# A change to a kernel

A Trainium2 kernel in raw Bass for eight cores. Each change is traced through the code before it is run; then its result is given, and at the end why.

## The inputs

From the reference program:

~~~python
D_MODEL = 1024
BATCH = 16
SEQ = 2048
DEPTH = 1
MEM_LEN = 256
EPS = 1e-6
ROPE_THETA = 10000.0
NEG = -1e30
ATT_HEAD_DIM = 64
ATT_SLOTS = 8
DIL_GROUPS = ((128, 1), (512, 4), (2048, 16))
N_GROUPS = 3
ATT_HEADS = ATT_SLOTS * N_GROUPS
ATT_QKV = ATT_HEADS * ATT_HEAD_DIM
ATT_OUT = ATT_SLOTS * ATT_HEAD_DIM
ML_HEADS = 4
ML_HEAD_DIM = 128
ML_WIDTH = ML_HEADS * ML_HEAD_DIM
ML_GATES = 4 * ML_HEADS
ML_CHUNK = 128
ML_CONV = 5
CX_HEADS = 4
CX_HEAD_DIM = 128
CX_WIDTH = CX_HEADS * CX_HEAD_DIM
N_BRANCH = 3
N_IN = 3 * ATT_QKV + 4 * ML_WIDTH + ML_GATES + CX_WIDTH + N_BRANCH * D_MODEL
D_FF = 2816
kernel_name = "hybrid_dilated_mlstm_memxattn_block"
def setup_inputs(seed: int = 0) -> dict:
    key = jax.random.key(seed)
    ks = iter(jax.random.split(key, 32))
    f32 = jnp.float32
    nrm = lambda shape, fan_in: jax.random.normal(next(ks), shape, f32) * (fan_in ** -0.5)
    gain = lambda shape: 1.0 + 0.02 * jax.random.normal(next(ks), shape, f32)
    small = lambda shape: 0.02 * jax.random.normal(next(ks), shape, f32)
    x = jax.random.normal(next(ks), (BATCH, SEQ, D_MODEL), f32)
    mem = jax.random.normal(next(ks), (BATCH, MEM_LEN, D_MODEL), f32)
    norm_ffn1 = gain((DEPTH, D_MODEL))
    w_ffn1_in = nrm((DEPTH, D_MODEL, 2 * D_FF), D_MODEL)
    w_ffn1_out = nrm((DEPTH, D_FF, D_MODEL), D_FF)
    norm_mix = gain((DEPTH, D_MODEL))
    norm_mem = gain((DEPTH, D_MODEL))
    w_in = nrm((DEPTH, D_MODEL, N_IN), D_MODEL)
    att_q_gain = gain((DEPTH, ATT_HEAD_DIM))
    att_k_gain = gain((DEPTH, ATT_HEAD_DIM))
    ml_conv_w = nrm((DEPTH, ML_CONV, 2 * ML_WIDTH), ML_CONV)
    ml_conv_b = small((DEPTH, 2 * ML_WIDTH))
    forget_offset = (jnp.array([0.0, 1.0, 0.0, 1.0], f32)[:, None]
                     * jnp.linspace(3.0, 6.0, ML_HEADS, dtype=f32)[None, :])
    ml_gate_b = (0.1 * jax.random.normal(next(ks), (DEPTH, 4, ML_HEADS), f32)
                 + forget_offset[None]).reshape(DEPTH, ML_GATES)
    ml_out_gain = gain((DEPTH, ML_WIDTH))
    cx_q_gain = gain((DEPTH, CX_HEAD_DIM))
    cx_k_gain = gain((DEPTH, CX_HEAD_DIM))
    w_mem_kv = nrm((DEPTH, D_MODEL, 2 * CX_WIDTH), D_MODEL)
    mix_gate_b = small((DEPTH, N_BRANCH * D_MODEL))
    w_br_att = nrm((DEPTH, ATT_OUT, D_MODEL), ATT_OUT)
    w_br_ml = nrm((DEPTH, ML_WIDTH, D_MODEL), ML_WIDTH)
    w_br_cx = nrm((DEPTH, CX_WIDTH, D_MODEL), CX_WIDTH)
    w_out = nrm((DEPTH, D_MODEL, D_MODEL), D_MODEL)
    norm_ffn2 = gain((DEPTH, D_MODEL))
    w_ffn2_in = nrm((DEPTH, D_MODEL, 2 * D_FF), D_MODEL)
    w_ffn2_out = nrm((DEPTH, D_FF, D_MODEL), D_FF)
    norm_final = gain((DEPTH, D_MODEL))
    return {"x": x, "mem": mem, "norm_ffn1": norm_ffn1, "w_ffn1_in": w_ffn1_in, "w_ffn1_out": w_ffn1_out,
            "norm_mix": norm_mix, "norm_mem": norm_mem, "w_in": w_in, "att_q_gain": att_q_gain,
            "att_k_gain": att_k_gain, "ml_conv_w": ml_conv_w, "ml_conv_b": ml_conv_b, "ml_gate_b": ml_gate_b,
            "ml_out_gain": ml_out_gain, "cx_q_gain": cx_q_gain, "cx_k_gain": cx_k_gain, "w_mem_kv": w_mem_kv,
            "mix_gate_b": mix_gate_b, "w_br_att": w_br_att, "w_br_ml": w_br_ml, "w_br_cx": w_br_cx,
            "w_out": w_out, "norm_ffn2": norm_ffn2, "w_ffn2_in": w_ffn2_in, "w_ffn2_out": w_ffn2_out,
            "norm_final": norm_final}
~~~

## The kernel

This version passes the check below. Parts that the changes do not touch are left out, as marked.

~~~python
import numpy as np
import concourse.bass as bass
import concourse.mybir as mybir
from concourse.bass_utils import run_bass_kernel_spmd
F32 = mybir.dt.float32
BF16 = mybir.dt.bfloat16
AF = mybir.ActivationFunctionType
ALU = mybir.AluOpType
AX = mybir.AxisListType
_WRITE_KEYS = ("out", "accum_out", "ap")
_DT_SIZE = {}
def _dsize(dt):
# ... lines 13 to 18 left out
def _regions(ap):
# ... lines 20 to 23 left out
        nm = ap.tensor.name
# ... lines 25 to 35 left out
    nm = ap.tensor.name
# ... lines 37 to 47 left out
    return [(nm, p0, p0 + pcnt, q * es, (q + ext) * es) for q in starts]
def _overlap(a, b):
# ... lines 50 to 56 stand in the diff
        self.kwargs = kwargs
        self.deps = {}
# ... lines 59 to 61 left out
        self.dma = dma
# ... lines 63 to 66 left out
        self.rt = 0.0
# ... lines 68 to 72 left out
        def f(**kwargs):
            return self._s._add(self._k, name, kwargs)
# ... lines 75 to 112 left out
class Sched:
    ENGS = ("pe", "act", "dve", "pool", "sp")
    def __init__(self, nc, n_sp=24, n_pool=12):
        self.nc = nc
        self.recs = []
        self.tr = {}
        self.bank = {}
        self.nslots = {"sp": n_sp, "pool": n_pool}
        self.pe = _Proxy(self, "pe")
        self.act = _Proxy(self, "act")
# ... lines 123 to 131 stand in the diff
    def _cost(self, rec):
        k = rec.kwargs
        e = rec.eng
        rec.aset = None
        if rec.dma:
            o = k["out"]
            nb = o.shape[0] * _free(o) * max(_dsize(o.dtype), _dsize(k["in_"].dtype)) if str(o.space) != "DRAM" else k["in_"].shape[0] * _free(k["in_"]) * _dsize(k["in_"].dtype)
            rec.cost = 550.0 if e == "pool" else 100.0
            rec.lat = 2000.0
            return nb
        if e == "pe":
            if rec.name == "transpose":
                n = _free(k["in_"])
                n = 128
                f4 = k["in_"].dtype == F32
# ... lines 147 to 156 stand in the diff
                c = 4 * n / 2.4 + 10
            rec.cost = c
            rec.lat = 300.0
# ... lines 160 to 179 left out
        tens = [v for v in ins]
# ... lines 181 to 183 left out
        if e == "dve":
            rate = 1.0
            if not psum:
                if len(tens) == 2:
                    if rec.name == "tensor_tensor" and all16:
                        rate = 2.0
                elif rec.name in ("tensor_copy", "tensor_scalar"):
# ... lines 191 to 200 stand in the diff
        rec = _Rec(key, name, kwargs, dma)
        rec.seq = len(self.recs)
        rec.prio = rec.seq + self.bias
        self.recs.append(rec)
# ... lines 205 to 215 left out
        rec.know = self._cost(rec)
# ... lines 217 to 270 left out
        rec.deps = list(deps.values())
        return rec
    def schedule(self):
        recs = self.recs
# ... lines 275 to 278 left out
        ready = {e: [] for e in self.ENGS}
        future = {e: [] for e in self.ENGS}
        avail = {e: 0.0 for e in self.ENGS}
# ... lines 282 to 287 stand in the diff
        left = len(recs)
        nxt = 0
        done = bytearray(len(recs))
# ... lines 291 to 308 stand in the diff
            r = None
            if e == "act" and cur_set is not None and re_[0][2].aset not in (None, cur_set):
                lim = re_[0][0] + self.act_win
                cand = [x for x in re_ if x[0] <= lim and x[2].aset in (None, cur_set)]
# ... lines 313 to 324 left out
            end = s + cost
            r.start = s
            avail[e] = end
            busy[e] += cost
            if r.dma:
                dma_free = max(dma_free, s) + r.know / 180.0
# ... lines 331 to 338 stand in the diff
                t = end if (e == "pe" and x.eng == "pe") else fin
                if x.rt < t:
                    x.rt = t
                x.nd -= 1
                if x.nd == 0:
                    _push(future[x.eng], (x.rt, x.seq, x))
# ... lines 345 to 347 left out
    def emit(self, sems):
        engsem = sems
        allr = sorted(self.recs, key=lambda r: r.pos)
        last = {}
# ... lines 352 to 377 left out
        for r in allr:
# ... lines 379 to 412 left out
            waits[r.seq] = [(sk, v) for sk, (v, d) in need.items()]
        def replay(key, eng):
            for rec in self.q[key]:
                for sk, v in waits[rec.seq]:
                    eng.wait_ge(engsem[sk], v)
# ... lines 418 to 422 left out
            if key == "sp":
                for slot, r in self.dma_last.items():
                    eng.wait_ge(engsem[slot], r.dval)
                for e in ("pe", "act", "dve", "pool"):
                    if tot[e]:
                        eng.wait_ge(engsem[e], tot[e])
# ... lines 429 to 456 left out
D = 1024
SEQ = 2048
DFF = 2816
NIN = 10256
MEMLEN = 256
NCORES = 8
EPS = 1e-6
# ... lines 464 to 466 left out
V_NF1, V_NMIX, V_NF2, V_NFIN, V_NMEM = 0, 8, 16, 24, 32
V_GQ, V_GK = 40, 41
V_CW = 42
V_CB = 82
V_MLG = 90
V_CXQ, V_CXK = 94, 95
V_GB = 96
# ... lines 474 to 487 left out
    A, B = a[:, None], a[None, :]
# ... lines 489 to 499 left out
    m2 = []
    for w in range(4):
        bq = 32 * w + np.arange(32)[None, :]
# ... lines 503 to 561 left out
        self.top = 0
    def alloc(self, nbytes, align=64):
        off = (self.top + align - 1) // align * align
        self.top = off + nbytes
        assert self.top <= self.cap, ("arena overflow", self.top, self.cap)
        return off
    def view(self, off, dt, shape, p0=0, p1=128):
        es = _dsize(dt)
        n = 1
        for s in shape:
            n *= s
        nb = n * es
        assert off % 4 == 0 and nb % 4 == 0
        ap = self.t[p0:p1, off // 4:(off + nb) // 4]
        if es != 4:
            ap = ap.bitcast(dt)
        if len(shape) > 1:
            names = ["a%d" % i for i in range(len(shape))]
            ap = ap.rearrange("p (%s) -> p %s" % (" ".join(names), " ".join(names)),
                              **{nm: s for nm, s in zip(names, shape)})
        return ap
    def new(self, dt, shape, p0=0, p1=128):
        n = 1
        for s in shape:
            n *= s
        off = self.alloc(n * _dsize(dt))
        return self.view(off, dt, shape, p0, p1)
class Rot:
    def __init__(self, items):
        self.items = list(items)
        self.i = 0
    def next(self):
        v = self.items[self.i % len(self.items)]
        self.i += 1
        return v
# ... lines 597 to 602 left out
def build(nseq=2):
    from contextlib import ExitStack
    nc = bass.Bass("TRN2", target_bir_lowering=False)
    def dr(name, shape, kind="ExternalInput", dt=F32):
        return nc.dram_tensor(name, list(shape), dt, kind=kind).ap()
    x_d = dr("x", [nseq, 4, 128, 8, 512])
    mem_d = dr("mem", [nseq, MEMLEN, D])
# ... lines 610 to 612 left out
    wst_d = dr("wst", [60, 128, 8, 128])
# ... lines 614 to 616 left out
    wck_d = dr("wck", [4, 128, 8, 128])
    wcv_d = dr("wcv", [128, 8, 512])
    wbr_d = dr("wbr", [3, 8, 128, 4, 128])
    wout_d = dr("wout", [8, 128, 8, 128])
    vecs_d = dr("vecs", [128, NV])
    cmat_d = dr("cmat", [128, 4, 128])
# ... lines 623 to 629 stand in the diff
    with ExitStack() as st:
        arena_t = st.enter_context(nc.sbuf_tensor("arena", [128, ARENA_BYTES // 4], F32))
        ps = st.enter_context(nc.psum_tensor("ps", [128, 8, 512], F32))
        A = Arena(arena_t, ARENA_BYTES)
        S = Sched(nc)
        def bank(b, n=512, p0=0, p1=128):
            return ps[p0:p1, b, 0:n]
        def banks(b0, nb, p0=0, p1=128):
            return ps[p0:p1, b0:b0 + nb, :].rearrange("p a b -> p (a b)")
# ... lines 639 to 642 left out
        cmat = A.new(F32, [4, 128])
        amask = A.new(BF16, [3584])
        dvec = A.new(F32, [8])
        S.dma(out=vecs, in_=vecs_d)
        S.dma(out=cbf, in_=cbf_d, queue="pool")
        ident_f = cmat[:, 0, :]
        tri_le_f, tri_ge_f, ones_f = cmat[:, 1, :], cmat[:, 2, :], cmat[:, 3, :]
        ident_b, ones_b, blk_b, tri_le_b, tri_ge_b, psw_b = (cbf[:, i, :] for i in range(6))
        xoff = A.alloc(65536)
        xT = A.view(xoff, F32, [4, 8, 512])
        hT = A.new(BF16, [8, SEQ])
        base = A.top
        def vcol(c, n=1):
            return vecs[:, c:c + n]
        flip = [0]
        def evac(out, in_):
            flip[0] ^= 1
            if flip[0]:
                S.act.activation(out=out, in_=in_, func=AF.Copy)
# ... lines 662 to 672 stand in the diff
        nr1 = Rot([A.view(noff[0] + 6144 + i * 2048, F32, [512]) for i in range(2)])
        nrs = Rot([A.view(noff[0] + 10240 + i * 2048, F32, [512]) for i in range(2)])
        A.cap = noff[0]
        RR, RX, RN = (base, noff[0]), (xoff, xoff + 65536), (noff[0], ARENA_BYTES)
        def regions(*rs):
            cur = [list(r) for r in rs]
            def new(dt, shape):
                nb = _dsize(dt)
                for q in shape:
                    nb *= q
                for r in cur:
                    o = (r[0] + 63) // 64 * 64
                    if o + nb <= r[1]:
                        r[0] = o + nb
                        return A.view(o, dt, shape)
                raise AssertionError(("region full", cur, nb))
            return new
        def interleave(*lists):
            n = [len(x) for x in lists]
            pos = [0] * len(lists)
            while True:
                best = None
                for i, x in enumerate(lists):
                    if pos[i] < n[i]:
                        f = (pos[i] + 0.5) / n[i]
                        if best is None or f < best[0]:
                            best = (f, i)
                if best is None:
                    return
                i = best[1]
                lists[i][pos[i]]()
                pos[i] += 1
# ... lines 705 to 719 left out
        def norm_tb(gcol, tb):
            rstd = rstd_of(tb)
            for kc in range(8):
                S.dve.scalar_tensor_tensor(out=hT[:, kc, tb * 512:(tb + 1) * 512], in0=xT[:, tb, kc, :],
                                           scalar=vcol(gcol + kc), in1=rstd, op0=ALU.mult, op1=ALU.mult)
        def final_tb(b, tb):
            rstd = rstd_of(tb)
            for kc in range(8):
                xs_ = xT[:, tb, kc, :]
                S.dve.scalar_tensor_tensor(out=xs_, in0=xs_, scalar=vcol(V_NFIN + kc), in1=rstd, op0=ALU.mult, op1=ALU.mult)
                if kc % 2 == 1:
                    S.dma(out=out_d[b, tb, :, kc - 1:kc + 1, :], in_=xT[:, tb, kc - 1:kc + 1, :])
# ... lines 732 to 764 stand in the diff
                                    start=(jj == 0), stop=(jj == 10))
                    xs = xT[:, tb, d, :]
                    S.dve.scalar_tensor_tensor(out=xs, in0=bank(bk), scalar=0.5, in1=xs, op0=ALU.mult, op1=ALU.add)
                if half == 0:
                    for d in range(8):
                        w2 = w2rot.next()
# ... lines 771 to 773 left out
                else:
                    for d in range(8):
                        S.dma(out=w2all[d], in_=wb_d[d, :, 11:22, :], queue="pool")
                    for tb in range(4):
                        for d in range(8):
                            outmm(w2all[d], d, tb, OB.next())
                        post_tb(tb)
# ... lines 781 to 873 stand in the diff
                                       identity=ident_b)
                    for q in range(4):
# ... lines 876 to 905 stand in the diff
                if tb == 0:
                    w = wrot.next()
                    S.dma(out=w, in_=wst_d[32 + hd], queue="pool")
                    hold["w"] = w
                w = hold["w"]
                braw = PR_.next()
# ... lines 912 to 914 left out
                sq = sqr.next()
                S.act.activation(out=sq, in_=bank(braw), func=AF.Square)
                hold[i] = {"braw": braw, "sq": sq}
            def s2(i):
# ... lines 919 to 925 stand in the diff
                S.dve.scalar_tensor_tensor(out=cq, in0=bank(h_["braw"]), scalar=dvec[:, 1:2], in1=rstd_,
                                           op0=ALU.mult, op1=ALU.mult)
                h_["cq"] = cq
            def s3(i):
                hd, tb = its[i]
# ... lines 931 to 937 left out
            def s4(i):
                hd, tb = its[i]
                h_ = hold.pop(i)
                pt = h_["pt"]
                bn, bd = PC.next(), PC.next()
                for kt in range(2):
                    S.pe.matmul(out=bank(bn), lhsT=cv[:, kt, hd * 128:(hd + 1) * 128], rhs=pt[:, kt, :],
# ... lines 945 to 954 stand in the diff
                def st_(step=step):
                    if step < n_it:
# ... lines 957 to 959 left out
                    if 0 <= step - 2 < n_it:
                        s3(step - 2)
# ... lines 962 to 970 stand in the diff
                if s_ == 1:
                    new = regions(RX)
                q_ = [new(BF16, [SEQ]) for _ in range(3)]
                k_ = [new(BF16, [2, SEQ]) for _ in range(3)]
                v_ = [new(BF16, [16, 192]) for _ in range(3)]
                sets.append((q_, k_, v_))
                if s_ == 0:
                    wrot = Rot([new(BF16, [8, 128]) for _ in range(3)])
                    rope = new(F32, [2, SEQ])
                    ptr = Rot([new(BF16, [512]) for _ in range(6)])
                else:
                    kstr = Rot([new(BF16, [SEQ]) for _ in range(2)])
                    ytr = Rot([new(BF16, [512]) for _ in range(2)])
# ... lines 984 to 992 stand in the diff
                    S.dve.memset(ap=k_[g][64:128, 0, :].bitcast(F32), constant=0.0)
                    S.dve.memset(ap=k_[g][0:64, 1, :].bitcast(F32), constant=0.0)
                    S.dve.memset(ap=v_[g][:, :, 64:128], constant=1.0)
# ... lines 996 to 999 left out
            def proj_steps(p):
                q_, k_, v_ = sets[p % 2]
# ... lines 1002 to 1069 left out
            def core_steps(p):
# ... lines 1071 to 1126 left out
                def pv(i):
# ... lines 1128 to 1132 left out
                    for ka, qv, col, n, va, of in ents:
                        S.pe.matmul(out=of(bk), lhsT=va, rhs=pt[:, col:col + n], start=ctx["first"], stop=False,
                                    skip_group_check=True)
                        ctx["first"] = False
                    if fin is not None:
                        w_, sl = fin
                        a0, d0 = (0, 64) if sl == 0 else (64, 0)
# ... lines 1140 to 1148 stand in the diff
                    def st_(i=i):
                        if i < n:
                            qk(i)
                        if 0 <= i - 2 < n:
# ... lines 1153 to 1167 stand in the diff
            def tok_ap(kc, g, tile):
                if g == 0:
                    return hT[:, kc, tile * 128:(tile + 1) * 128]
                if g == 1:
                    c, u = divmod(tile, 4)
                    return res_view(hT[:, kc, :], 4)[:, c, u * 128:(u + 1) * 128]
                return res_view(hT[:, kc, :], 16)[:, tile, :]
# ... lines 1175 to 1189 stand in the diff
            nr = regions(RR, RN)
            wmif = nx(BF16, [8, 16])
# ... lines 1192 to 1316 left out
            def stage2(hd):
# ... lines 1318 to 1419 left out
                for t4 in range(4):
                    steps.append(lambda t4=t4: fin(t4))
                return steps
            s1 = stage1(0)
            for f in s1[:4]:
                f()
# ... lines 1426 to 1461 stand in the diff
    return nc
_CACHE = {}
# ... lines 1464 to 1484 left out
~~~

## The check

Each version is built for the chip and then run in the instruction-level simulator with its race detector on. The run must end, and the outputs must be finite and agree with the reference within bounds. A version can fail by a data race, a semaphore race, a deadlock, NaN or inf, wrong values, a read of memory that it has not written, or a refusal by the build. The simulator fills memory that was never written with NaN and refuses most reads of bytes that still belong to an earlier tile.

## Change 1, to the kernel above

~~~diff
--- before.py
+++ after.py
@@ -50,7 +50,7 @@
     return a[1] < b[2] and b[1] < a[2] and a[3] < b[4] and b[3] < a[4]
 class _Rec:
     __slots__ = ("eng", "name", "kwargs", "deps", "succ", "nd", "inc", "dma", "dsem", "dval", "seq", "cnt", "pre",
-                 "cost", "lat", "aset", "prio", "rt", "know", "pos", "start")
+                 "cost", "lat", "aset", "prio", "rt", "know", "pos", "start", "fin")
     def __init__(self, eng, name, kwargs, dma):
         self.eng = eng
         self.name = name
@@ -123,9 +123,12 @@
         self.dve = _Proxy(self, "dve")
         self.pool = _Proxy(self, "pool")
         self.bias = 0
-        self.window = 6000
+        self.shared = 0.0
+        self.look = 1000
     def dma(self, out, in_, queue="sp", after=None):
         rec = self._add(queue, "dma_start", dict(out=out, in_=in_), dma=True)
+        if str(out.space) == "DRAM":
+            rec.prio -= self.bias + 1000
         if after is not None and after not in rec.deps:
             rec.deps.append(after)
         return rec
@@ -147,10 +150,12 @@
             else:
                 n = _free(k["rhs"])
                 f4 = k["rhs"].dtype == F32
-            c = max(n / 2.4 + 4.0, 30.0)
+            c = max(n / 2.4 + 3.0, 26.0)
             if rec.name != "transpose":
-                if k["rhs"].ap[-1][0] > 1 or k["out"].ap[-1][0] > 1:
+                if k["rhs"].ap[-1][0] > 1:
                     c *= 2
+                if k["out"].ap[-1][0] > 1:
+                    c = c * 1.6 if n > 32 else 30.0
                 if k["lhsT"].ap[-1][0] > 1:
                     c = max(c, 112.0)
             if f4:
@@ -191,10 +196,12 @@
                     rate = 4.0 if all16 else 2.0
             rec.cost = (nin / rate + 150.0) / 0.96
             if len(tens) == 2 and not psum:
-                rec.cost *= 1.1
+                rec.cost = rec.cost * 1.1 + self.shared
             rec.lat = 180.0
         else:
             rec.cost = 200.0 + nin * 2.05 if len(tens) == 2 else 200.0 + nin * 1.0
+            if any(v.ap[-1][0] > 1 for v in tens):
+                rec.cost += 500.0
             rec.lat = 200.0
         return 0
     def _add(self, key, name, kwargs, dma=False):
@@ -282,6 +289,8 @@
         self.q = {e: [] for e in self.ENGS}
         cur_set = None
         dma_free = 0.0
+        prog = 0
+        now = 0.0
         for r in recs:
             if r.nd == 0:
                 _push(future[r.eng], (0.0, r.seq, r))
@@ -291,18 +300,31 @@
         order = 0
         busy = {e: 0.0 for e in self.ENGS}
         while left:
-            best = None
+            best = late = None
             for e in self.ENGS:
                 if ready[e]:
                     s = avail[e]
+                    t = ready[e][0]
+                    if t[2].dma and min(t[0], t[2].seq) > prog + self.look:
+                        if late is None or t[0] < late[2]:
+                            late = (s, e, t[0])
+                        if not future[e]:
+                            continue
+                        s = max(s, future[e][0][0])
+                        if future[e][0][2].dma and min(future[e][0][2].prio, future[e][0][2].seq) > prog + self.look:
+                            continue
                 elif future[e]:
                     s = max(avail[e], future[e][0][0])
                 else:
                     continue
                 if best is None or s < best[0]:
                     best = (s, e)
+            if best is None:
+                best = (max(now, late[0]), late[1])
+            now = max(now, best[0])
             s, e = best
             fe, re_ = future[e], ready[e]
+            avail[e] = s
             while fe and fe[0][0] <= s:
                 _, sq, r = _pop(fe)
                 _push(re_, (r.prio, sq, r))
@@ -331,8 +353,11 @@
                 fin = max(end, dma_free) + r.lat
             else:
                 fin = end + r.lat
+            r.fin = fin
             r.pos = order
             order += 1
+            if e == "pe" and r.prio == r.seq and r.seq > prog:
+                prog = r.seq
             self.q[e].append(r)
             left -= 1
             for x in r.succ:
@@ -623,7 +648,7 @@
     cbf_d = dr("cbf", [128, 6, 128])
     amask_d = dr("amask", [128, 3584])
     rope_d = dr("rope", [128, 2, SEQ])
-    ysp_d = [[dr("scr_y%d_%d" % (bi, p), [128, SEQ], kind="Internal", dt=BF16) for p in range(4)] for bi in range(2)]
+    ysp_d = [[dr("scr_y%d_%d" % (bi, p), [128, SEQ], kind="Internal", dt=BF16) for p in range(4)] for bi in range(3)]
     xsp_d = [dr("scr_x%d" % tb, [128, 8, 512], kind="Internal") for tb in range(4)]
     vsp_d = [dr("scr_v%d" % g, [128, 8, 16, 64], kind="Internal", dt=BF16) for g in range(3)]
     ARENA_BYTES = 212480
@@ -662,11 +687,10 @@
             else:
                 S.dve.tensor_copy(out=out, in_=in_)
         xl = []
-        def load_x(b):
-            for tb in range(4):
-                for k2 in range(4):
-                    r_ = S.dma(out=xT[:, tb, 2 * k2:2 * k2 + 2, :], in_=x_d[b, tb, :, 2 * k2:2 * k2 + 2, :])
-                xl.append(r_)
+        def load_x(b, tb, paced=False):
+            for k2 in range(4):
+                xl.append(S.dma(out=xT[:, tb, 2 * k2:2 * k2 + 2, :], in_=x_d[b, tb, :, 2 * k2:2 * k2 + 2, :],
+                                after=xl[-3] if paced and len(xl) > 3 else None))
         NT = 16384
         noff = [ARENA_BYTES - NT]
         nsq = Rot([A.view(noff[0] + i * 1024, BF16, [512]) for i in range(6)])
@@ -732,33 +756,59 @@
         def ffn(wa_d, wb_d, post_tb, first=False):
             m = A.top
             act = A.new(BF16, [11, SEQ])
-            woff = A.alloc(7 * 4096)
-            wrot = Rot([A.view(woff + i * 4096, BF16, [2, 8, 128]) for i in range(7)])
+            woff = A.alloc(9 * 4096)
+            wv = [A.view(woff + i * 4096, BF16, [2, 8, 128]) for i in range(9)]
+            wrot = Rot([wv[i] for i in (7, 8, 6, 5, 0, 1, 2, 3, 4)])
             w2all = [A.view(woff + d * 2816, BF16, [11, 128]) for d in range(8)]
-            w2rot = Rot([A.new(BF16, [11, 128]) for _ in range(2)])
+            w2rot = Rot([A.view(woff + 28672 + i * 2816, BF16, [11, 128]) for i in range(2)])
             sgrot = Rot([A.new(BF16, [1024]) for _ in range(2)])
             setflip = 0
             OB = Rot(list(range(7)))
+            def up(jj, wb, c0, nb, b0, b1):
+                for n in range(nb):
+                    for gu, bb in ((0, b0), (1, b1)):
+                        for kc in range(8):
+                            S.pe.matmul(out=bank(bb + n), lhsT=wb[:, gu, kc, :], rhs=hT[:, kc, c0 + n * 512:c0 + (n + 1) * 512],
+                                        start=(kc == 0), stop=(kc == 7))
+                sg = sgrot.next()[:, 0:nb * 512]
+                S.act.activation(out=sg, in_=banks(b0, nb), func=AF.Silu)
+                S.dve.tensor_tensor(out=act[:, jj, c0:c0 + nb * 512], in0=banks(b1, nb), in1=sg, op=ALU.mult)
+            j0 = 0
+            if first:
+                j0 = 7
+                wbs = {}
+                have = []
+                seq_ = ["x0", "w0", "w1", "x1", "w2", "w3", "x2", "w4", "w5", "x3", "w6"]
+                BP = Rot([0, 2, 4])
+                for it in seq_:
+                    i = int(it[1])
+                    if it[0] == "x":
+                        load_x(0, i, True)
+                        S.bias = -200
+                        norm_tb(V_NF1, i)
+                        S.bias = 0
+                        have.append(i)
+                        todo = [(i, q) for q in sorted(wbs)]
+                    else:
+                        wb = wrot.next()
+                        xl.append(S.dma(out=wb[:, 0], in_=wa_d[i], queue="pool", after=xl[-3]))
+                        xl.append(S.dma(out=wb[:, 1], in_=wa_d[22 + i], queue="pool", after=xl[-3]))
+                        wbs[i] = wb
+                        todo = [(q, i) for q in have]
+                    for tb, q in todo:
+                        bb = BP.next()
+                        up(q, wbs[q], tb * 512, 1, bb, bb + 1)
             for half in range(2):
                 for jj in range(11):
                     j = half * 11 + jj
+                    if j < j0:
+                        continue
                     wb = wrot.next()
-                    aft = xl[min(j, 3)] if first and j < 7 else None
-                    S.dma(out=wb[:, 0], in_=wa_d[j], queue="pool", after=aft)
-                    S.dma(out=wb[:, 1], in_=wa_d[22 + j], queue="pool", after=aft)
+                    S.dma(out=wb[:, 0], in_=wa_d[j], queue="pool")
+                    S.dma(out=wb[:, 1], in_=wa_d[22 + j], queue="pool")
                     for th in range(2):
-                        b0 = 4 * setflip
+                        up(jj, wb, th * 1024, 2, 4 * setflip, 4 * setflip + 2)
                         setflip ^= 1
-                        for n in range(2):
-                            for gu in range(2):
-                                t0 = th * 1024 + n * 512
-                                for kc in range(8):
-                                    S.pe.matmul(out=bank(b0 + gu * 2 + n), lhsT=wb[:, gu, kc, :],
-                                                rhs=hT[:, kc, t0:t0 + 512], start=(kc == 0), stop=(kc == 7))
-                        sg = sgrot.next()
-                        S.act.activation(out=sg, in_=banks(b0, 2), func=AF.Silu)
-                        S.dve.tensor_tensor(out=act[:, jj, th * 1024:(th + 1) * 1024], in0=banks(b0 + 2, 2),
-                                            in1=sg, op=ALU.mult)
                 def outmm(w2, d, tb, bk):
                     for jj in range(11):
                         S.pe.matmul(out=bank(bk), lhsT=w2[:, jj, :], rhs=act[:, jj, tb * 512:(tb + 1) * 512],
@@ -781,93 +831,120 @@
             A.top = m
         P2 = Rot([0, 2])
         P1 = Rot([4, 5, 6, 7])
-        def merge_out(ycx, post_tb):
-            m = A.top
-            yh = [A.new(BF16, [4, 1024]) for _ in range(2)]
-            cT = A.new(BF16, [8, 1024])
-            wo = [A.new(BF16, [8, 128]) for _ in range(8)]
-            wbr = Rot([A.new(BF16, [4, 128]) for _ in range(3)])
-            wgr = Rot([A.new(BF16, [8, 128]) for _ in range(3)])
-            grot = Rot([A.new(F32, [512]) for _ in range(2)])
-            trot = Rot([A.new(F32, [512]) for _ in range(3)])
-            PR = Rot([0, 2, 4])
+        nm = regions(RN)
+        ya3 = nm(BF16, [SEQ])
+        yc01 = nm(BF16, [4, 1024])
+        RN2 = (RN[0] + 12288, RN[1])
+        def merge_out(post_tb):
+            new = regions(RR)
+            ym01 = new(BF16, [4, 1024])
+            ya2 = new(BF16, [SEQ])
+            cT = new(BF16, [8, SEQ])
+            wgr = Rot([new(BF16, [8, 128]) for _ in range(5)])
+            wbr = Rot([new(BF16, [4, 128]) for _ in range(5)])
+            grot = Rot([new(F32, [512]) for _ in range(4)])
+            wo = [new(BF16, [8, 128]) for _ in range(8)]
+            newx = regions((RX[0] + 32768, RX[1]))
+            ym23, yc23 = newx(BF16, [4, 1024]), newx(BF16, [4, 1024])
+            newx = regions((RX[0] + 55296, RX[1]))
+            ya0, ya1 = newx(BF16, [SEQ]), newx(BF16, [SEQ])
+            ya = [ya0, ya1, ya2, ya3]
+            yp = {1: [ym01, ym23], 2: [yc01, yc23]}
+            PR = Rot([4, 6, 0, 2])
             OB = Rot([6, 0, 1, 2, 3, 4, 5])
-            for th in range(2):
-                for bi in range(2):
-                    for p in range(4):
-                        S.dma(out=yh[bi][:, p, :], in_=ysp_d[bi][p][:, th * 1024:(th + 1) * 1024])
-                for d in range(8):
-                    wbs, wgs = [], []
-                    for bi in range(3):
-                        wb = wbr.next()
-                        S.dma(out=wb, in_=wbr_d[bi, d], queue="pool")
-                        wbs.append(wb)
-                        wg = wgr.next()
-                        S.dma(out=wg, in_=wst_d[36 + bi * 8 + d], queue="pool")
-                        wgs.append(wg)
-                    if d >= 4 and th == 0:
-                        for q in (2 * d - 8, 2 * d - 7):
-                            S.dma(out=wo[q], in_=wout_d[q], queue="pool")
-                    for n in range(2):
-                        t0 = th * 1024 + n * 512
-                        prods = []
-                        for bi in range(3):
-                            b0 = PR.next()
-                            for kc in range(8):
-                                S.pe.matmul(out=bank(b0 + 1), lhsT=wgs[bi][:, kc, :], rhs=hT[:, kc, t0:t0 + 512],
-                                            start=(kc == 0), stop=(kc == 7))
-                            for kc in range(4):
-                                rhs = ycx[:, kc, t0:t0 + 512] if bi == 2 else yh[bi][:, kc, n * 512:(n + 1) * 512]
-                                S.pe.matmul(out=bank(b0), lhsT=wbs[bi][:, kc, :], rhs=rhs, start=(kc == 0), stop=(kc == 3))
-                            g = grot.next()
-                            S.act.activation(out=g, in_=bank(b0 + 1), func=AF.Sigmoid, bias=vcol(V_GB + bi * 8 + d), scale=1.0)
-                            t_ = trot.next()
-                            S.dve.tensor_tensor(out=t_, in0=bank(b0), in1=g, op=ALU.mult)
-                            prods.append(t_)
-                        S.dve.tensor_tensor(out=prods[0], in0=prods[0], in1=prods[1], op=ALU.add)
-                        S.dve.tensor_tensor(out=cT[:, d, n * 512:(n + 1) * 512], in0=prods[0], in1=prods[2], op=ALU.add)
-                for n in range(2):
-                    tb = th * 2 + n
-                    for d2 in range(8):
-                        bk = OB.next()
+            def load_yp(bi, hf):
+                for p in range(4):
+                    S.dma(out=yp[bi][hf][:, p, :], in_=ysp_d[bi][p][:, hf * 1024:(hf + 1) * 1024])
+            def yv(bi, kc, n):
+                if bi == 0:
+                    return ya[kc][:, n * 512:(n + 1) * 512]
+                return yp[bi][n // 2][:, kc, (n % 2) * 512:(n % 2 + 1) * 512]
+            BO = (1, 2, 0)
+            load_yp(1, 0)
+            load_yp(2, 0)
+            for q in range(3):
+                S.dma(out=ya[q], in_=ysp_d[0][q])
+            for d in range(8):
+                wbs, wgs = [], []
+                for bi in BO:
+                    wg = wgr.next()
+                    S.dma(out=wg, in_=wst_d[36 + bi * 8 + d], queue="pool")
+                    wgs.append(wg)
+                    wb = wbr.next()
+                    S.dma(out=wb, in_=wbr_d[bi, d], queue="pool")
+                    wbs.append(wb)
+                S.dma(out=wo[d], in_=wout_d[d], queue="pool")
+                if d == 0:
+                    load_yp(1, 1)
+                    load_yp(2, 1)
+                if 2 <= d < 6:
+                    lastmm = [r for r in S.recs[-60:] if r.eng == "pe"][-1]
+                    for q in (2 * d - 4, 2 * d - 3):
+                        S.dma(out=xT[:, q // 4, 2 * (q % 4):2 * (q % 4) + 2], in_=xsp_d[q // 4][:, 2 * (q % 4):2 * (q % 4) + 2],
+                              after=lastmm)
+                for n in range(4):
+                    t0 = n * 512
+                    prods = []
+                    for bq, bi in enumerate(BO):
+                        b0 = PR.next()
                         for kc in range(8):
-                            S.pe.matmul(out=bank(bk), lhsT=wo[d2][:, kc, :], rhs=cT[:, kc, n * 512:(n + 1) * 512],
+                            S.pe.matmul(out=bank(b0 + 1), lhsT=wgs[bq][:, kc, :], rhs=hT[:, kc, t0:t0 + 512],
                                         start=(kc == 0), stop=(kc == 7))
-                        xs = xT[:, tb, d2, :]
-                        S.dve.tensor_tensor(out=xs, in0=bank(bk), in1=xs, op=ALU.add)
-                    post_tb(tb)
-            A.top = m
+                        for kc in range(4):
+                            S.pe.matmul(out=bank(b0), lhsT=wbs[bq][:, kc, :], rhs=yv(bi, kc, n), start=(kc == 0), stop=(kc == 3))
+                        g = grot.next()
+                        S.act.activation(out=g, in_=bank(b0 + 1), func=AF.Sigmoid, bias=vcol(V_GB + bi * 8 + d), scale=1.0)
+                        S.dve.tensor_tensor(out=g, in0=bank(b0), in1=g, op=ALU.mult)
+                        prods.append(g)
+                        if bq == 1:
+                            S.dve.tensor_tensor(out=prods[0], in0=prods[0], in1=prods[1], op=ALU.add)
+                    S.dve.tensor_tensor(out=cT[:, d, n * 512:(n + 1) * 512], in0=prods[0], in1=prods[2], op=ALU.add)
+            for tb in (2, 3):
+                for k2 in range(4):
+                    S.dma(out=xT[:, tb, 2 * k2:2 * k2 + 2], in_=xsp_d[tb][:, 2 * k2:2 * k2 + 2])
+            for tb in range(4):
+                for d2 in range(8):
+                    bk = OB.next()
+                    for kc in range(8):
+                        S.pe.matmul(out=bank(bk), lhsT=wo[d2][:, kc, :], rhs=cT[:, kc, tb * 512:(tb + 1) * 512],
+                                    start=(kc == 0), stop=(kc == 7))
+                    xs = xT[:, tb, d2, :]
+                    S.dve.tensor_tensor(out=xs, in0=bank(bk), in1=xs, op=ALU.add)
+                post_tb(tb)
         def cross_branch(b):
-            m = A.top
-            yT = A.new(BF16, [4, SEQ])
-            m2 = A.top
-            memt = A.new(F32, [2, D])
-            memn = A.new(BF16, [2, D])
-            junk = A.new(BF16, [D])
-            memnT = A.new(BF16, [8, 256])
-            ckT = A.new(BF16, [4, 256])
-            cv = A.new(BF16, [2, 512])
-            ssm = A.new(F32, [4])
-            wcv = A.new(BF16, [8, 512])
-            wrot = Rot([A.new(BF16, [8, 128]) for _ in range(2)])
-            sqr = Rot([A.new(BF16, [512]) for _ in range(2)])
-            r1 = A.new(F32, [512])
-            rstd = A.new(F32, [512])
-            cqr = Rot([A.new(BF16, [512]) for _ in range(2)])
-            ptr = Rot([A.new(BF16, [2, 512]) for _ in range(2)])
-            rinv = A.new(F32, [512])
-            S.dve.memset(ap=ssm, constant=0.0)
-            S.dma(out=wcv, in_=wcv_d, queue="pool")
-            for kt in range(2):
-                S.dma(out=memt[:, kt, :], in_=mem_d[b, kt * 128:(kt + 1) * 128, :])
-            for kt in range(2):
+            nw, nz = regions((RX[0], RX[0] + 20480)), regions((RX[0] + 25088, RX[0] + 55296))
+            nv, ny = regions((RX[0] + 20480, RX[0] + 24576)), regions((RX[0] + 63488, RX[1]))
+            memt = nz(F32, [2, D])
+            wcv = nz(BF16, [8, 512])
+            memn = nz(BF16, [2, D])
+            memnT = nz(BF16, [8, 256])
+            ckT = nz(BF16, [4, 256])
+            cv = nz(BF16, [2, 512])
+            ssm = nz(F32, [4])
+            junk = memnT.rearrange("p a b -> p (a b)")[:, 0:D]
+            wrot = Rot([nv(BF16, [8, 128]) for _ in range(2)])
+            sqp = Rot([nz(BF16, [256]) for _ in range(2)])
+            sqr = Rot([nw(BF16, [512]) for _ in range(2)])
+            cqr = Rot([nw(BF16, [512]) for _ in range(2)])
+            ptr = Rot([nw(BF16, [2, 512]) for _ in range(2)])
+            ytr = Rot([nw(BF16, [512]) for _ in range(2)])
+            r1r = Rot([nw(F32, [512]) for _ in range(4)])
+            r1 = ny(F32, [256])
+            rstd = ny(F32, [256])
+            PX = Rot([0, 1])
+            def pa():
+                S.dve.memset(ap=ssm, constant=0.0)
+                S.dma(out=wcv, in_=wcv_d, queue="pool")
+                for kt in range(2):
+                    S.dma(out=memt[:, kt, :], in_=mem_d[b, kt * 128:(kt + 1) * 128, :])
+            def pb(kt):
                 S.act.activation(out=junk, in_=memt[:, kt, :], func=AF.Square, accum_out=ssm[:, kt:kt + 1])
                 S.act.activation(out=ssm[:, 2 + kt:3 + kt], in_=ssm[:, kt:kt + 1], func=AF.Ln, bias=EPS, scale=1.0 / D)
                 S.act.activation(out=ssm[:, 2 + kt:3 + kt], in_=ssm[:, 2 + kt:3 + kt], func=AF.Exp, scale=-0.5)
                 S.dve.tensor_scalar(out=memn[:, kt, :], in0=memt[:, kt, :], scalar1=ssm[:, 2 + kt:3 + kt], scalar2=None,
                                     op0=ALU.mult)
                 for hb in range(2):
-                    bk = P1.next()
+                    bk = PX.next()
                     for q in range(4):
                         kc = hb * 4 + q
                         S.pe.transpose(out=bankb(bk)[:, q * 128:(q + 1) * 128], in_=memn[:, kt, kc * 128:(kc + 1) * 128],
@@ -876,30 +953,29 @@
                         kc = hb * 4 + q
                         S.act.activation(out=memnT[:, kc, kt * 128:(kt + 1) * 128], in_=bankb(bk)[:, q * 128:(q + 1) * 128],
                                          func=AF.Copy, scale=vcol(V_NMEM + kc))
-            for hd in range(4):
+            def pc(hd):
                 w = wrot.next()
                 S.dma(out=w, in_=wck_d[hd], queue="pool")
-                braw, bss = P1.next(), P1.next()
+                braw, bss = PX.next(), PX.next()
                 for kc in range(8):
                     S.pe.matmul(out=bank(braw, 256), lhsT=w[:, kc, :], rhs=memnT[:, kc, :], start=(kc == 0), stop=(kc == 7))
-                sq = sqr.next()
-                S.act.activation(out=sq[:, 0:256], in_=bank(braw, 256), func=AF.Square)
-                S.pe.matmul(out=bank(bss, 256), lhsT=ones_b, rhs=sq[:, 0:256], start=True, stop=True)
-                S.act.activation(out=r1[:, 0:256], in_=bank(bss, 256), func=AF.Ln, bias=EPS, scale=1.0 / 128)
-                S.act.activation(out=rstd[:, 0:256], in_=r1[:, 0:256], func=AF.Exp, scale=-0.5)
-                S.dve.scalar_tensor_tensor(out=ckT[:, hd, :], in0=bank(braw, 256), scalar=vcol(V_CXK), in1=rstd[:, 0:256],
+                sq = sqp.next()
+                S.act.activation(out=sq, in_=bank(braw, 256), func=AF.Square)
+                S.pe.matmul(out=bank(bss, 256), lhsT=ones_b, rhs=sq, start=True, stop=True)
+                S.act.activation(out=r1, in_=bank(bss, 256), func=AF.Ln, bias=EPS, scale=1.0 / 128)
+                S.act.activation(out=rstd, in_=r1, func=AF.Exp, scale=-0.5)
+                S.dve.scalar_tensor_tensor(out=ckT[:, hd, :], in0=bank(braw, 256), scalar=vcol(V_CXK), in1=rstd,
                                            op0=ALU.mult, op1=ALU.mult)
-            for kt in range(2):
-                bk = P1.next()
+            def pd(kt):
+                bk = PX.next()
                 for kc in range(8):
                     S.pe.matmul(out=bank(bk), lhsT=memnT[:, kc, kt * 128:(kt + 1) * 128], rhs=wcv[:, kc, :],
                                 start=(kc == 0), stop=(kc == 7))
                 evac(cv[:, kt, :], bank(bk))
+            prep = [pa] + [lambda kt=kt: pb(kt) for kt in range(2)] + [lambda hd=hd: pc(hd) for hd in range(4)]
+            prep += [lambda kt=kt: pd(kt) for kt in range(2)]
             its = [(hd, tb) for hd in range(4) for tb in range(4)]
-            PR_, PC = Rot([4, 5]), Rot([6, 7])
-            r1r = Rot([r1, A.new(F32, [512])])
-            rstdr = Rot([rstd, A.new(F32, [512])])
-            rinvr = Rot([rinv, A.new(F32, [512])])
+            PR_, PC = Rot([0, 1]), Rot([2, 3])
             hold = {}
             def s1(i):
                 hd, tb = its[i]
@@ -919,7 +995,8 @@
                 h_ = hold[i]
                 bss = PC.next()
                 S.pe.matmul(out=bank(bss), lhsT=ones_b, rhs=h_["sq"], start=True, stop=True)
-                r1_, rstd_ = r1r.next(), rstdr.next()
+                r1_ = r1r.next()
+                rstd_ = r1_
                 S.act.activation(out=r1_, in_=bank(bss), func=AF.Ln, bias=EPS, scale=1.0 / 128)
                 S.act.activation(out=rstd_, in_=r1_, func=AF.Exp, scale=-0.5)
                 cq = cqr.next()
@@ -945,10 +1022,13 @@
                                 start=(kt == 0), stop=(kt == 1))
                 for kt in range(2):
                     S.pe.matmul(out=bank(bd), lhsT=ones_b, rhs=pt[:, kt, :], start=(kt == 0), stop=(kt == 1))
-                r1_, rinv_ = r1r.next(), rinvr.next()
+                r1_ = r1r.next()
+                rinv_ = r1_
                 S.act.activation(out=r1_, in_=bank(bd), func=AF.Ln)
                 S.act.activation(out=rinv_, in_=r1_, func=AF.Exp, scale=-1.0)
-                S.dve.tensor_tensor(out=yT[:, hd, tb * 512:(tb + 1) * 512], in0=bank(bn), in1=rinv_, op=ALU.mult)
+                yt = ytr.next()
+                S.dve.tensor_tensor(out=yt, in0=bank(bn), in1=rinv_, op=ALU.mult)
+                S.dma(out=ysp_d[2][hd][:, tb * 512:(tb + 1) * 512], in_=yt)
             n_it = len(its)
             steps = []
             for step in range(n_it + 3):
@@ -962,9 +1042,8 @@
                     if 0 <= step - 3 < n_it:
                         s4(step - 3)
                 steps.append(st_)
-            A.top = m2
-            return yT, m, steps
-        def attention_branch(b, vstage_only=False):
+            return prep, steps
+        def attention_branch(b, cxs):
             new = regions(RR)
             sets = []
             for s_ in range(2):
@@ -984,9 +1063,10 @@
             new = regions(RN)
             sqr = Rot([new(BF16, [512]) for _ in range(2)])
             rgr = Rot([new(BF16, [512]) for _ in range(2)])
-            r1r = Rot([new(F32, [512]) for _ in range(2)])
             t1r = Rot([new(F32, [512]) for _ in range(2)])
             t2r = Rot([new(F32, [512]) for _ in range(2)])
+            r1r = Rot([new(F32, [512]) for _ in range(2)])
+            S.shared = 300.0
             S.dma(out=rope, in_=rope_d)
             for q_, k_, v_ in sets:
                 for g in range(3):
@@ -1140,9 +1220,10 @@
                         r1 = r1r.next()
                         S.act.activation(out=r1[a0:a0 + 64, :], in_=ps[d0:d0 + 64, bk, :], func=AF.Ln)
                         S.act.activation(out=r1[a0:a0 + 64, :], in_=r1[a0:a0 + 64, :], func=AF.Exp, scale=-1.0)
-                        yt = ytr.next()
+                        yt = ytr.next() if p < 3 else ya3[:, w_ * 512:(w_ + 1) * 512]
                         S.dve.tensor_tensor(out=yt[a0:a0 + 64, :], in0=ps[a0:a0 + 64, bk, :], in1=r1[a0:a0 + 64, :], op=ALU.mult)
-                        S.dma(out=ysp_d[0][p][a0:a0 + 64, w_ * 512:(w_ + 1) * 512], in_=yt[a0:a0 + 64, :])
+                        if p < 3:
+                            S.dma(out=ysp_d[0][p][a0:a0 + 64, w_ * 512:(w_ + 1) * 512], in_=yt[a0:a0 + 64, :])
                 n = len(units)
                 steps = []
                 for i in range(n + 2):
@@ -1153,15 +1234,14 @@
                             pv(i - 2)
                     steps.append(st_)
                 return steps
-            for f in proj_steps(0):
-                f()
+            interleave(proj_steps(0), cxs)
             for p in range(3):
                 interleave(core_steps(p), proj_steps(p + 1))
             return core_steps(3)
         def v_stage():
             new = regions(RX)
             vw = Rot([new(BF16, [8, 512]) for _ in range(2)])
-            vst = Rot([new(BF16, [8, 4, 64]) for _ in range(2)])
+            vst = Rot([new(BF16, [8, 2, 64]) for _ in range(2)])
             VB = Rot([6, 7])
             def res_view(ap2d, r):
                 return ap2d.rearrange("p (i r) -> p r i", r=r)
@@ -1175,15 +1255,15 @@
             for g in range(3):
                 w = vw.next()
                 S.dma(out=w, in_=wav_d[g], queue="pool")
-                for t4 in range(4):
+                for t4 in range(8):
                     v = vst.next()
-                    for ti in range(4):
+                    for ti in range(2):
                         bk = VB.next()
                         for kc in range(8):
-                            S.pe.matmul(out=bank(bk), lhsT=tok_ap(kc, g, t4 * 4 + ti), rhs=w[:, kc, :],
+                            S.pe.matmul(out=bank(bk), lhsT=tok_ap(kc, g, t4 * 2 + ti), rhs=w[:, kc, :],
                                         start=(kc == 0), stop=(kc == 7))
                         evac(v[:, :, ti, :], bank(bk).rearrange("p (s d) -> p s d", s=8))
-                    S.dma(out=vsp_d[g][:, :, t4 * 4:(t4 + 1) * 4, :], in_=v)
+                    S.dma(out=vsp_d[g][:, :, t4 * 2:(t4 + 1) * 2, :], in_=v)
         LNA = float(-0.5 * np.log(128.0))
         def mlstm_branch(b):
             nx = regions((RX[0] + 24576, RX[1]))
@@ -1426,36 +1506,35 @@
             gates()
             for f in s1[4:]:
                 f()
+            prep, cxs = cross_branch(b)
             for hd in range(4):
-                interleave(stage2(hd), stage1(hd + 1) if hd < 3 else [])
+                interleave(stage2(hd), stage1(hd + 1) if hd < 3 else prep)
+            return cxs
         S.dve.tensor_scalar(out=dvec[:, 0:1], in0=vecs[:, V_GQ:V_GQ + 1], scalar1=0.125, scalar2=None, op0=ALU.mult)
         S.dve.tensor_scalar(out=dvec[:, 1:2], in0=vecs[:, V_CXQ:V_CXQ + 1], scalar1=float(128 ** -0.5), scalar2=None, op0=ALU.mult)
         S.dve.tensor_scalar(out=dvec[:, 2:6], in0=vcol(V_MLG, 4), scalar1=0.5, scalar2=None, op0=ALU.mult)
         for b in range(nseq):
-            S.bias = -300 if b else 0
-            load_x(b)
-            if b == 0:
-                S.dma(out=cmat, in_=cmat_d)
-            for tb in range(4):
-                norm_tb(V_NF1, tb)
-            S.bias = 0
-            if b == 0:
-                S.dma(out=amask, in_=amask_d, queue="pool")
+            if b:
+                S.bias = -300
+                for tb in range(4):
+                    load_x(b, tb)
+                for tb in range(4):
+                    norm_tb(V_NF1, tb)
+                S.bias = 0
             def mix_tb(tb):
                 norm_tb(V_NMIX, tb)
                 S.dma(out=xsp_d[tb], in_=xT[:, tb])
             ffn(w1a_d, w1b_d, mix_tb, first=(b == 0))
+            if b == 0:
+                S.dma(out=cmat, in_=cmat_d)
+                S.dma(out=amask, in_=amask_d, queue="pool")
             S.bias = 4500
             v_stage()
             S.bias = 0
-            mlstm_branch(b)
-            last = attention_branch(b)
-            ycx, mk, cxs = cross_branch(b)
-            interleave(last, cxs)
-            for tb in range(4):
-                S.dma(out=xT[:, tb], in_=xsp_d[tb])
-            merge_out(ycx, lambda tb: norm_tb(V_NF2, tb))
-            A.top = mk
+            for f in attention_branch(b, mlstm_branch(b)):
+                f()
+            S.shared = 0.0
+            merge_out(lambda tb: norm_tb(V_NF2, tb))
             ffn(w2a_d, w2b_d, lambda tb: final_tb(b, tb))
         run_sched(nc, S)
         build.last_sched = S
~~~

### Trace

1. Hunks in order.
- The scheduler: `fin`, `shared`, `look`, new cost figures, earlier priority for DRAM stores, and late DMAs skipped until `prog` catches up.
- DRAM: `ysp_d` grows to 3 branches.
- `load_x` now takes one tb and can be paced.
- `ffn`: nine weight slots, `w2rot` placed over slots 7 and 8, helper `up`, and an interleaved start for `first`.
- `merge_out`: its buffers now lie in RR, RX and RN.
- `cross_branch`: its buffers move into RX, it uses banks 0-3, its y goes to `ysp_d[2]`, and it returns `prep, steps`.
- `attention_branch`: `r1r` moves last in RN, `cxs` is interleaved with `proj_steps(0)`, and `ya3` is kept on chip for p=3.
- `v_stage`: half-size `vst`.
- `mlstm_branch`: `prep` is interleaved with `stage2(3)`.
- Main loop: reordered.

2. Scheduler: can a skipped DMA stall it? A skipped engine leaves its offer in `late`, and `if best is None` takes that offer. With work left in an acyclic dependency graph some queue holds a record, so one of the two is set. `_add` and `emit` still derive order from byte regions, although most of their lines are left out. Costs only change order. `avail[e] = end` keeps each engine's time rising.

3. Space, with NV taken as 120 (96 + 24 gate columns) and the usual 64-byte rounding:
- vecs 0..480, cbf 512..2048, cmat ..4096, amask ..11264, dvec ..11296.
- xoff 11328..76864, hT ..109632. `base` is 109632.
- noff is 212480-16384 = 196096, so RR has 86464 bytes. The vecs and cbf allocations are left out, so this is close but not exact.
- `ffn`: 45056 + 36864 + 4096 = 86016, which fits by 448.
- `merge_out`: 8192+4096+32768+10240+5120+8192+16384 = 84992, which fits.

4. `ffn` start. x0 appends four entries, so `xl[-3]` exists for w0. Slots are handed out 7, 8, 6, 5, 0, 1, 2 for jj 0..6, all distinct. Each pair (tb, jj) is run once: w0,w1 on x0; x1 with both; and so on to w6 on four tbs. That gives 28 pairs, and the loop resumes at j=7. `w2rot` covers woff+28672..34304, which is slots 7 and 8 only; reuse is a tracked WAR. Complete.

5. `merge_out` buffers. RX: tb 0,1 of xT use 0..32768. yp uses 32768..49152, ya0 and ya1 use 55296..63488. RN: ya3 0..4096, yc01 4096..12288. xT tb 2,3 reload after all gate products, and `norm_tb` scratch comes later still. Does `grot` with 4 slots cover three live products? The fourth call starts the next n, and the fifth reuses the first slot after its final read was issued. That holds. ya3 lies over `sqr` and `rgr` of the projections, which are over by `core_steps(3)`; r1r now sits at 12288..16384, clear of it.

6. Cross buffers in RX, as offsets:
- nw: sqr 0..2048, cqr 2048..4096, ptr 4096..8192, ytr 8192..10240, r1r four slots 10240, 12288, 14336, 16384, ending at 18432.
- nv: wrot 20480..24576.
- nz: memt 25088..33280, wcv ..41472, memn ..45568, memnT ..49664, ckT 49664..51712, cv 51712..53760, then ssm and sqp.

Are mLSTM buffers from RX+24576 upward dead when `prep` runs beside `stage2(3)`? Those lines are left out; nothing is concluded.

7. Attention set 1, from `new = regions(RX)`: q_ 3 x 4096 gives 0..12288. k_ 3 x 8192 gives 12288..36864. v_ 3 x 6144 gives 36864..55296. kstr takes 55296..63488 and ytr 63488..65536. So cross scratch lies over set 1. That is sound for data that `proj_steps(1)` rewrites, since `interleave(proj_steps(0), cxs)` comes first. The question is the constants.

8. Order of issue: `attention_branch(b, mlstm_branch(b))` evaluates its argument first, so `prep` writes ckT and cv. Then `for q_, k_, v_ in sets:` memsets both sets, before the interleave that runs cross s1..s4. Address tracking preserves exactly this order; it cannot restore overwritten content.

9. First consequence. v_[2] starts at 36864+12288 = 49152, with rows of 384 bytes and ones at bytes 128..256 of each. Row 1 puts ones at 49664..49792, the first 64 columns of ckT head 0. Row 7 puts them at 51968..52096, inside cv: bytes 256..384, which is kt 0, head 1, columns 0..63. s4 then reads `lhsT=cv[:, kt, hd * 128:(hd + 1) * 128]`. The cross keys and values therefore hold 1.0 in about a third of their columns. Wrong, but finite.

10. Second consequence, in the other direction. `S.dve.memset(ap=k_[g][64:128, 0, :].bitcast(F32), constant=0.0)` zeroes k_[0] index 0, bytes 12288..16384, partitions 64..127. Afterwards cross s2 and s4 write slots 1 and 2 of r1r, 12288..14336 and 14336..16384, on all 128 partitions with fp32 Ln and Exp results. Slot 3 covers half of index 1, where partitions 0..63 should be zero. wrot puts query weights over k_[1] index 0.

11. Are the zeros restored before p=1? The body of `proj_steps` is left out, but the only printed clearing is the one-time one. It exists because projections fill just one half of each padded k; neither the memsets nor the projection body were changed to follow cross. Set 1's first core comes after these writes.

12. What do the bytes mean? An fp32 value read as two bf16 gives a high half that is ordinary and a low half of mantissa bits. A low half has an all-ones exponent field in roughly 1 of 256 cases. Slots 1 and 2 hold 1024 fp32 words on 64 affected partitions, 65536 low halves, so around 256 inf or NaN patterns. The padded QK matmul contracts over those partitions; inf or NaN times q enters the logits, and the exp and sums carry it. Other patterns are finite but huge, which overflow exp as well.

13. Remaining: `v_stage` writes 8 x 2 tiles per group, covering 16; RX use is 16384+4096 = 20480. The ysp_d[2] stores cover 4 heads x 4 tbs before `load_yp(2, ...)`. No added DMA touches PSUM.

14. Weighing: the overlaps follow from printed sizes and issue order on every schedule. The cross damage is finite and would fail the comparison alone. The padding damage should make non-finite attention logits at p=1, caught on the way or in the output. The residual doubt is the unseen projection body, which would leave wrong values instead. The forecast is NaN or inf.

Verdict before the run: it produces NaN or inf (chance of passing: 5 in 100).

### Result

The version produced NaN or inf.

~~~text
NonfiniteError: arena has 64 nan elements, 0.390625%
~~~

## Trying a fix

Steps 10 to 12 found it. The 64 nan elements are 0.390625% of 16384, the size of a 128 by 128 key tile; likely one column on partitions 64..127, since `ones_b` gives `r1r` equal rows. Step 9's ones share the cause. Set 1's constants must be written after `cxs`.

~~~diff
--- before.py
+++ after.py
@@ -1069,5 +1069,6 @@
             S.shared = 300.0
             S.dma(out=rope, in_=rope_d)
-            for q_, k_, v_ in sets:
+            def pads(s_):
+                q_, k_, v_ = sets[s_]
                 for g in range(3):
                     S.dve.memset(ap=k_[g][64:128, 0, :].bitcast(F32), constant=0.0)
@@ -1235,5 +1236,7 @@
                     steps.append(st_)
                 return steps
+            pads(0)
             interleave(proj_steps(0), cxs)
+            pads(1)
             for p in range(3):
                 interleave(core_steps(p), proj_steps(p + 1))
~~~

Set 0 gets its zeros and ones before its projections. Set 1 gets them after the last cross step and before `proj_steps(1)`, so neither side overwrites the other, and address tracking orders the memsets behind the cross reads. No buffer is added. The risk lies in left-out lines: four follow the memsets, and the banks of `proj_steps` and the mLSTM buffers under `prep` are not printed. A second fault there could now show. Chance of passing: 85 in 100.

The patched version gave wrong values.

~~~text
output 0 (16, 2048, 1024): relative error 1.826e-01 (under 2e-2 is asked for); farthest at (7, 101, 154): 1.178726315498352 for -0.015332933515310287
~~~

### A second try, on top of the first

The non-finite fault is gone, and a second fault that it hid now shows. The relative error is 1.826e-01 where under 2e-2 is asked for; the values are finite. The trace missed the alias `junk = memnT.rearrange("p a b -> p (a b)")[:, 0:D]`. `memnT` has 8 x 256 elements per partition, and D is 1024, so `junk` is its `kc` 0..3 for both `kt`. `pb(0)` fills columns 0..127 of every `kc`; then the Square of `pb(1)` writes `junk` over those of `kc` 0..3, and `pb(1)` restores only columns 128..255. `pc` and `pd` therefore build keys and values for half of the memory from squares. The scratch must be dead through both `pb` calls. `ckT` has 4 x 256 = 1024 elements and is first written in `pc`.

~~~diff
--- before.py
+++ after.py
@@ -922,5 +922,5 @@
             cv = nz(BF16, [2, 512])
             ssm = nz(F32, [4])
-            junk = memnT.rearrange("p a b -> p (a b)")[:, 0:D]
+            junk = ckT.rearrange("p a b -> p (a b)")[:, 0:D]
             wrot = Rot([nv(BF16, [8, 128]) for _ in range(2)])
             sqp = Rot([nz(BF16, [256]) for _ in range(2)])
~~~

Both Squares now land in `ckT`, which `pc` rewrites in full for its four heads before any cross step reads it, so `memnT` keeps both halves. The size matches exactly, the dtype is the same and no space is added; address tracking orders the overwrite. What remains is the unseen mLSTM buffers under `prep` and the unseen projection banks, but the other printed merge, feed-forward and `v_stage` indices recount correctly. Chance of passing: 88 in 100.

The patched version passed the check.

The run confirms that both patches together give finite outputs within bounds; it shows nothing of a chip, on which the patched version was not run. The second patch was never tested without the first. Both cure their faults, and the change stays whole. Only the early issue of set 1's nine memsets is given up. "for half of the memory from squares" is too wide: in those 128 rows only `kc` 0..3 of eight held squares.

## Why change 1 failed

Two rules decide the case, and both come from the code. Tracked order preserves issue order, so a constant that is still to be read must be written, or written again, after any other use of its bytes. In the older passing kernel the cross branch ran after the last projection, beside `core_steps(3)`, with its buffers in RR, so set 1's padding had no later borrower before its readers. A chip would contract the same garbage, so it would be harmed too.

The second rule concerns scratch inside one phase. A discarded output is still a write, and its bytes must hold nothing live at any repeat of the step that writes it. The older kernel gave `junk` its own buffer, `A.new(BF16, [D])`. The change laid it over a tensor that the two calls of `pb` fill piece by piece. Tracking kept the second Square behind the first call's copies, so there was no race, only lost data. `ckT` is free until both calls are over.

The trace in hindsight. The forecast of NaN or inf was right. Steps 10 to 12 decided it, and their offsets agree with the code. The checker stopped at the arena operand, earlier than the logits named in step 14.

Step 11 rested on the left-out `proj_steps` body; the first failure indicates that it does not restore the zeros. Step 3 assumed NV. Step 6 left the mLSTM overlap open; the printed hunks do not settle it, but the patched version passed with that layout unchanged.

Step 6 also listed `memnT` among the cross buffers without following the `junk` alias over it, and so missed the fault that the second run showed. The ones over `ckT` and `cv` in step 9 follow from the printed order. Their separate effect was not run, and writing set 1's constants after the cross steps removes it.

To carry over. When a change lends a buffer's bytes to another phase, find the constants written there only once (zero padding, columns of ones). For every reader of them that comes after the borrower, check that they are written between the borrower's last access and that reader. Do the same for scratch laid over a live tensor: follow it through every repeat of the step that writes it, because the first repeat may be harmless and the second not.
